# A change to a kernel

A Trainium2 kernel in Tile. Each change is traced through the code before it is run; then its result is given, and at the end why.

## The inputs

From the reference program:

~~~python
D_MODEL = 1024
BATCH = 1
SEQ = 512
DEPTH = 2
HEAD_DIM = 64
N_SB_HEADS = 4
N_MOBA_HEADS = 4
N_MLA_HEADS = 4
N_NSA_HEADS = 4
N_MEM_HEADS = 4
MEM_LEN = 256
BRANCH_W = 4 * HEAD_DIM
N_BRANCHES = 5
Q_BLOCK = 128
MOBA_BLOCK = 256
MOBA_TOPK = 3
MLA_Q_RANK = 256
MLA_KV_RANK = 128
MLA_NOPE = 64
MLA_ROPE = 32
MLA_V = 64
ROPE_THETA = 10000.0
NSA_CMP_LEN = 32
NSA_CMP_STRIDE = 16
NSA_SEL_LEN = 64
NSA_TOPN = 16
NSA_WINDOW = 512
NSA_PHI_HIDDEN = 128
N_GROUPS = 4
EXPERTS_PER_GROUP = 4
N_EXPERTS = N_GROUPS * EXPERTS_PER_GROUP
D_EXPERT = 256
TOPK_IN_GROUP = 2
DEEPNORM_ALPHA = (2.0 * DEPTH) ** 0.25
DEEPNORM_BETA = (8.0 * DEPTH) ** -0.25
LN_EPS = 1e-5
RMS_EPS = 1e-6
NEG = -1e30
BIG = 1e30
IN_TOTAL = sum(IN_SIZES)
IN_SPLITS = tuple(int(c) for c in np.cumsum(IN_SIZES)[:-1])
kernel_name = 'hybrid_gated_sparse_mixers_hmoe'
~~~

The reference program's inputs, by name, type and shape:

~~~text
x: float32 [1, 512, 1024]
mem: float32 [1, 256, 1024]
w_in: float32 [2, 1024, 2860]
g_cq: float32 [2, 256]
g_ckv: float32 [2, 128]
w_uq: float32 [2, 256, 384]
w_ukv: float32 [2, 128, 512]
nsa_pe: float32 [2, 32, 64]
w_phi_k1: float32 [2, 2048, 128]
w_phi_k2: float32 [2, 128, 64]
w_phi_v1: float32 [2, 2048, 128]
w_phi_v2: float32 [2, 128, 64]
w_mem_kv: float32 [2, 1024, 512]
w_br: float32 [2, 5, 256, 1024]
w_gate: float32 [2, 5, 1024, 1024]
b_gate: float32 [2, 5, 1024]
w_out: float32 [2, 1024, 1024]
ln1_g: float32 [2, 1024]
ln1_b: float32 [2, 1024]
w_rg: float32 [2, 1024, 4]
b_rg: float32 [2, 4]
w_re: float32 [2, 4, 1024, 4]
b_re: float32 [2, 4, 4]
w_up: float32 [2, 16, 1024, 512]
w_down: float32 [2, 16, 256, 1024]
ln2_g: float32 [2, 1024]
ln2_b: float32 [2, 1024]
~~~

## The kernel

This version passes the check below. Parts that the changes do not touch are left out, as marked.

~~~python
import math
from contextlib import ExitStack
import numpy as np
import concourse.bass as bass
import concourse.tile as tile
from concourse import mybir
F32 = mybir.dt.float32
F32R = mybir.dt.float32r
BF16 = mybir.dt.bfloat16
I32 = mybir.dt.int32
U32 = mybir.dt.uint32
AF = mybir.ActivationFunctionType
ALU = mybir.AluOpType
AX = mybir.AxisListType
P = 128
D = 1024
S = 512
# ... lines 18 to 26 left out
CAP = 112
NE = 16
DE = 256
SLOPES = [2.0 ** (-2.0 * (h + 1)) for h in range(4)]
def host_constants():
# ... lines 32 to 40 left out
        cs[:, i, :NCMP] = np.where(d >= 0, d, BIGN)
    c["cstrip"] = cs
    half = 16
    freqs = np.power(np.float32(10000.0), -np.arange(half, dtype=np.float32) / np.float32(half)).astype(np.float32)
    ang = np.arange(S, dtype=np.float32)[None, :] * freqs[:, None]
    cos, sin = np.cos(ang).astype(np.float32), np.sin(ang).astype(np.float32)
    r = np.concatenate([cos, cos, -sin, sin], 0)
    c["rope"] = np.concatenate([r, r], 0)
    m = np.zeros((P, 2, P), np.float32)
    m[:, 0] = np.eye(P)
    m[:, 1] = np.triu(np.ones((P, P)), 1)
    q = np.arange(P)
    c["mask"] = np.where(np.arange(P + 1)[None, :] <= q[:, None], 0.0, -1e30).astype(np.float32)
    c["mats"] = m
    v = np.zeros((P, 48), np.float32)
    v[:, 0] = q >= 31
    v[:, 32:48] = np.arange(16, 0, -1) / 64.0
    v[:, 8:24] = float(CAP) * np.arange(16)
    v[:, 24:28] = SLOPES
    c["vec"] = v
    c["iota"] = np.tile(np.arange(CAP, dtype=np.float32), (P, 1))
    return c
class Trunk:
    def __init__(self, tc, A, C, out, dbg=None, upto=None):
# ... lines 65 to 71 stand in the diff
    def dump(self, name, ap):
        if name in self.dbg:
            self.nc.sync.dma_start(self.dbg[name], ap)
    def sb(self, pool, shape, tag, dt=F32):
        return pool.tile(shape, dt, tag=tag, name=self.nm(tag))
    def ps(self, tag, shape=(P, 512)):
        return self.pp[tag].tile(list(shape), F32, tag=tag, name=self.nm(tag))
    def hi(self, out, in_, scale=None, eng="act"):
        nc = self.nc
        if eng == "act":
            if scale is None:
                return nc.scalar.copy(out, in_)
            elif isinstance(scale, float):
                return nc.scalar.activation(out, in_, AF.Copy, scale=scale)
            else:
                return nc.scalar.activation(out, in_, AF.Copy, scale=scale)
        else:
            if scale is None:
                return nc.vector.tensor_copy(out, in_)
            else:
                return nc.vector.tensor_scalar(out, in_, scale, None, ALU.mult)
    def lo(self, out, in_, hi, scale=None, eng="dve"):
        nc = self.nc
        e = nc.vector if eng == "dve" else nc.gpsimd
        if scale is None:
# ... lines 97 to 119 stand in the diff
        self.mm(out, al, bh, False, stop)
    def tr(self, out, in_, k=P):
        return self.nc.tensor.transpose(out, in_, self.ident[:k, :k])
    def load_w(self, src, shape, tag="rw", pool=None):
        t = self.sb(pool or self.wp, [P, 1024 if tag == "rw" else 256], tag)
        n = 1
        for x in shape:
            n *= x
        v = t[:, :n]
        if len(shape) == 2:
            v = v.rearrange("p (a b) -> p a b", a=shape[0])
        if src is not None:
            self.loaded = self.nc.sync.dma_start(v, src)
        return v
    def after(self, i):
        return self.tc.issue_after(i.ins) if i else ExitStack()
    def split_w(self, raw, tag="wh", eng="dve", pool=None, after=(None, None)):
        a, b = raw.shape[1:]
        n = a * b if tag == "bh" else 1024
        t = self.sb(pool or self.wp, [P, 2, n], tag, F32R)
        h, l = (t[:, i, : a * b].rearrange("p (a b) -> p a b", a=a) for i in range(2))
        with self.after(after[0]):
            self.hi(h, raw)
        with self.after(after[1]):
# ... lines 144 to 147 left out
    def fm_tile(self, wh, wl, M=P, N=S, x=None, cut=1):
        o = self.ps("f")
        xh, xl = (self.xh, self.xl) if x is None else x
        for c in range(cut):
            n = slice(c * N // cut, (c + 1) * N // cut)
            for k in range(KT):
                for m, (a, b) in enumerate(((wh, xh), (wh, xl), (wl, xh))):
                    self.mm(o[:M, n], a[:, k, :M], b[:, k, n], c + k + m == 0, k == KT - 1 and m == 2, skip_group_check=cut > 1)
        return o
    def fm_chunk(self, w, c0, use, n=2, cut=1):
        for j in range(n):
            h, l = self.split_w(self.load_w(self.cols(w, c0 + j * P, P), (KT, P)))
            use(j, self.fm_tile(h, l, cut=cut))
            yield
    def tm_chunk(self, w, c0, use, x=None, nt=NT, outer="k"):
        xh, xl = (self.xh, self.xl) if x is None else x
        o = [self.ps("f") for _ in range(nt // 2)]
        hl = {}
        def part(g, kk, t):
# ... lines 167 to 172 left out
            for m, (a, b) in enumerate(((xh, h), (xh, l), (xl, h))):
                self.mm(d, a[:, k, sl], b[:, kk, :], k == 0 and m == 0 and t % 2 == 0, k == KT - 1 and m == 2, skip_group_check=True)
# ... lines 175 to 179 left out
        for t in range(nt):
# ... lines 181 to 183 left out
            use(t, o[t // 2][:, 256 * (t % 2) : 256 * (t % 2) + 256])
            yield
    H2 = (slice(0, 64), slice(64, 128))
    def q_stack(self, ps, rows, scale):
        q = self.sb(self.ap, [P, S], "qk", F32R)
        other = self.H2[rows.start == 0]
# ... lines 190 to 192 left out
    def k_pair(self, ps, n=S):
        out = []
        for r in self.H2:
            other = self.H2[r.start == 0]
            t = [self.sb(self.ap, [P, S], "qk", F32R) for _ in range(S // n - 1 or 2)]
# ... lines 198 to 202 left out
            out.append((kh, kl))
        return out
    def v_split(self, ps, nh=4):
# ... lines 206 to 210 left out
    def score_block(self, i, L, passes, strip, slope=1.0, gate=None, causal=False):
# ... lines 212 to 214 left out
        n = len(passes)
        for j, (qq, kk) in enumerate(passes):
            self.mm(s[:, :L], qq(sl), kk(slice(0, L)), j == 0, j == n - 1)
        if causal:
            nc.vector.tensor_tensor(s[:, sl], s[:, sl], self.mask[:, :P], ALU.subtract)
        e = self.sb(self.ap, [P, 516], "ne")
        st = self.sb(self.ap, [P, 4], "st")
        mn = st[:, 0:1]
        if strip is not None:
            nc.vector.tensor_tensor_reduce(e[:, :L], s[:, :L], strip, slope, 3.0e38, ALU.add, ALU.min, accum_out=mn)
            src = e[:, :L]
        else:
            nc.vector.tensor_reduce(mn, s[:, :L], AX.X, ALU.min)
            src = s[:, :L]
        nc.scalar.activation(e[:, :L], src, AF.Exp, bias=mn, scale=-1.0, accum_out=st[:, 1:2])
        nc.vector.reciprocal(st[:, 2:3], st[:, 1:2])
        if gate is None:
            nc.vector.tensor_scalar(e[:, :L], e[:, :L], st[:, 2:3], None, ALU.mult)
        else:
            nc.vector.tensor_scalar(e[:, :L], e[:, :L], st[:, 2:3], gate, ALU.mult, ALU.mult)
        return e
    def to_pt(self, e, nb, dst):
        h, l = dst
        ts = []
        def turn(b):
# ... lines 240 to 252 stand in the diff
        self.nc.vector.tensor_tensor(o32[at, :], pv[0:64, :S], tmp[0:64, :], ALU.add)
    def o_split(self, o32):
        o = self.sb(self.gp, [P, 2, S], "oh", F32R)
        h, l = o[:, 0, :], o[:, 1, :]
        self.hi(h, o32)
        self.lo(l, o32, h)
        return h, l
    def o_tile(self):
        return self.sb(self.gp, [P, S], "oo")
    def pt_tiles(self):
        h = self.sb(self.ap, [P, 13 * P], "pth", F32R)
        l = self.sb(self.ap, [P, 13 * P], "ptl", F32R)
        return h, l
    def causal_dst(self, pt, i, rev=False):
        out = []
        for t in pt:
            v = t.rearrange("p (c q) -> p c q", q=P)
            a = v[:, i : i + 3 * i + 1 : 3, :]
# ... lines 271 to 277 stand in the diff
            for m, t in enumerate(pt):
                self.mm(pv[:, P * j : S], vt(j), t[:, c0 : c0 + n], start and j == 0 and m == 0, stop and j == NT - 1 and m == 1)
    def causal_head(self, passes, vt, strip=0, slope=1.0):
        pt = self.pt_tiles()
        for i in range(NT):
            L = P * (i + 1)
# ... lines 284 to 292 stand in the diff
        A = self.A
        self.mk, self.mv = [], []
        mt = [self.sb(self.ap, [P, 2, MEM], "qk", F32R) for _ in range(KT)]
        for t in range(2):
            raw = self.load_w(A["mem"][0, t * P : (t + 1) * P, :], (D,))
            for g in range(2):
                x = self.ps(("pt", "s")[t])
                for j in range(4):
                    k = 4 * g + j
                    self.tr(x[:, j * P : (j + 1) * P], raw[:, k * P : (k + 1) * P])
                for j in range(4):
                    h = mt[4 * g + j][:, 0, t * P : (t + 1) * P]
                    self.hi(h, x[:, j * P : (j + 1) * P])
                    self.lo(mt[4 * g + j][:, 1, t * P : (t + 1) * P], x[:, j * P : (j + 1) * P], h)
        yield
        x = [self._K([m[:, i] for m in mt]) for i in range(2)]
        w = A["w_mem_kv"][l]
        for _ in self.tm_chunk(w, 256, lambda t, ps: self.mv.append(self.v_split(ps)), x, 2):
            pass
        yield
        for j in range(2):
            h, lw = self.split_w(self.load_w(self.cols(w, j * P, P), (KT, P)))
            self.mk += self.k_pair(self.fm_tile(h, lw, N=MEM, x=x), MEM)
        yield
    class _K:
        def __init__(self, tiles):
            self.tiles = tiles
        def __getitem__(self, at):
            return self.tiles[at[1]][:, at[2]]
    def mem_q(self, l, cut=1):
        self.mq = []
        def use(j, ps):
            for r in self.H2:
                self.mq.append(self.q_stack(ps, r, -0.125))
        yield from self.fm_chunk(self.A["w_in"][l], 2604, use, cut=cut)
    def mem_att(self, l, out):
        for pr in range(2):
            o32 = self.o_tile()
            out.append(o32)
            for hh in range(2):
                h = 2 * pr + hh
                q, k = self.mq[h], self.mk[h]
                pt = self.pt_tiles()
                for i in range(NT):
# ... lines 337 to 348 stand in the diff
        self.sv = []
        yield from self.tm_chunk(self.A["w_in"][l], 512, lambda t, ps: self.sv.append(self.v_split(ps)), outer=outer)
    def sb_qkv(self, l):
        w = self.A["w_in"][l]
        self.sq, self.sk = [], []
        def useq(j, ps):
            for r in self.H2:
                self.sq.append(self.q_stack(ps, r, 0.125))
        def usek(j, ps):
            self.sk += self.k_pair(ps)
        yield from self.fm_chunk(w, 0, useq)
        yield from self.fm_chunk(w, 256, usek)
    def sb_att(self, l, out):
        nc = self.nc
        for pr in range(2):
            o32 = self.o_tile()
            out.append(o32)
            for hh in range(2):
                h = 2 * pr + hh
                passes = self.std_passes(self.sq[h], self.sk[h])
                pt = self.pt_tiles()
                for i in range(NT):
                    L = P * (i + 1)
                    s = self.ps("s")
                    sl = slice(i * P, L)
                    for j, (qq, kk) in enumerate(passes):
                        self.mm(s[:, :L], qq(sl), kk(slice(0, L)), j == 0, j == 1)
                    nc.vector.tensor_tensor(s[:, sl], s[:, sl], self.mask[:, 1:], ALU.add)
                    t = self.sb(self.ap, [P, 516], "ne")
                    nc.scalar.activation(t[:, :L], s[:, :L], AF.Tanh, scale=0.5)
                    nc.vector.tensor_scalar(t[:, :L], t[:, :L], -0.5, 0.5, ALU.mult, ALU.add)
                    u = self.sb(self.ap, [P, 516], "ne")
                    nc.vector.memset(u[:, L : L + 1], 1.0)
                    nc.vector.tensor_tensor_scan(u[:, :L][:, ::-1], t[:, :L][:, ::-1], self.zeros.to_broadcast([P, L]), 1.0, ALU.mult, ALU.add)
# ... lines 383 to 391 stand in the diff
        w = self.A["w_in"][l]
        self.bq, self.bk, self.bv = [], [], []
        def useq(j, ps):
            for r in self.H2:
                self.bq.append(self.q_stack(ps, r, -0.125 / SLOPES[len(self.bq)]))
        def usek(j, ps):
            self.bk += self.k_pair(ps)
        yield from self.fm_chunk(w, 768, useq)
        yield from self.fm_chunk(w, 1024, usek)
        yield from self.tm_chunk(w, 1280, lambda t, ps: self.bv.append(self.v_split(ps)))
    def moba_att(self, l, out):
        for pr in range(2):
            o32 = self.o_tile()
            out.append(o32)
# ... lines 406 to 413 stand in the diff
        nc, A = self.nc, self.A
        w = A["w_in"][l]
        SC = -(96.0 ** -0.5)
        self.lq, self.lk, self.lv = [], [], []
        cq, sq, cc = {}, {}, {}
        for j, c0 in ((2, 1792), (0, 1536), (1, 1664)):
            h, lw = self.split_w(self.load_w(self.cols(w, c0, P), (KT, P)))
            p = self.fm_tile(h, lw)
            cq[j] = self.sb(self.ap, [P, S], "mt")
            nc.scalar.copy(cq[j], p)
            sq[j] = self.sb(self.ap, [P, 516], "ne")
            nc.scalar.activation(sq[j][:, :S], p, AF.Square)
            if j == 2:
                ss = self.sb(self.ap, [P, 16], "st8")
            o = self.ps("s")
            for t in range(NT):
                self.mm(o[:, 2 * t : 2 * t + 2], sq[j][:, t * P : (t + 1) * P], self.ones[:, 0:2], True, True)
            if j == 1:
                nc.vector.tensor_tensor(ss[:, 8:16], o[:, 0:8], ss[:, 8:16], ALU.add)
            else:
                nc.vector.tensor_copy(ss[:, 0:8] if j == 2 else ss[:, 8:16], o[:, 0:8])
            if j != 0:
                yield
        raw = self.load_w(None, (KT, 44))
        nc.sync.dma_start(raw[:, :, 0:32], self.cols(w, 1920, 32))
        nc.sync.dma_start(raw[:, :, 32:44], self.cols(w, 2592, 12))
        u = self.sb(self.wp, [P, 2, 1024], "wh", F32R)
# ... lines 441 to 466 left out
        def normed(c, js):
            rb = self.ps("s")
            for t in range(NT):
                self.tr(rb[:, t * P : (t + 1) * P], rk[:, c + 2 * t : c + 2 * t + 1].to_broadcast([P, P]))
# ... lines 471 to 479 left out
        for part in range(2):
# ... lines 481 to 485 left out
            us.append(u)
        yield
        ch, cl = cc[2][:, 0, :], cc[2][:, 1, :]
        for pr in range(2):
# ... lines 490 to 492 left out
            for r in self.H2:
# ... lines 494 to 499 left out
                self.lk.append((ka, kb))
            yield
        for t in range(NT):
# ... lines 503 to 505 left out
            self.lv.append(self.v_split(vp))
# ... lines 507 to 513 left out
        for h in range(4):
# ... lines 515 to 518 left out
            qp = self.ps("f")
            for k in range(2):
                self.mm3(qp, u[:, 0, k, :], u[:, 1, k, :], cc[k][:, 0, :], cc[k][:, 1, :], k == 0, k == 1)
            qa = self.sb(self.ap, [P, S], "qk", F32R)
            qb = self.sb(self.ap, [P, S], "qk", F32R)
            self.hi(qa[0:64, :], qp[0:64, :], SC)
            self.lo(qb[0:64, :], qp[0:64, :], qa[0:64, :], SC)
            r = self.sb(self.ap, [P, S], "ot")
            r2 = self.sb(self.ap, [P, S], "ot")
            nc.vector.tensor_tensor(r[64:96, :], qp[64:96, :], self.rope[64:96, :], ALU.mult)
            nc.vector.tensor_tensor(r2[64:96, :], qp[96:128, :], self.rope[96:128, :], ALU.mult)
            nc.vector.tensor_tensor(r[64:96, :], r[64:96, :], r2[64:96, :], ALU.add)
            self.hi(qa[64:96, :], r[64:96, :], SC)
            self.lo(qb[64:96, :], r[64:96, :], qa[64:96, :], SC)
            self.lq.append((qa, qb))
            yield
    def mla_att(self, l, out):
        for pr in range(2):
            o32 = self.o_tile()
            out.append(o32)
            for hh in range(2):
                h = 2 * pr + hh
                (qa, qb), (ka, kb) = self.lq[h], self.lk[h]
                K = slice(0, 96)
# ... lines 543 to 550 stand in the diff
        nc, A = self.nc, self.A
        w = A["w_in"][l]
        pe = self.sb(self.ap, [P, 2, 2, 64], "kt")
        nc.sync.dma_start(pe[:16, :, 0, :], A["nsa_pe"][l].rearrange("(a b) d -> a b d", b=2))
        nc.sync.dma_start(pe[:16, :, 1, :], A["nsa_pe"][l].rearrange("(a b) d -> a b d", b=2))
        pep = self.ps("f")
        for b in range(2):
            self.nc.tensor.transpose(pep[:, 16 * b : 16 * b + 16], pe[:16, b, :, :].rearrange("p a d -> p (a d)"), self.ident[:16, :16])
        peT = self.sb(self.ap, [P, 32], "peT")
        nc.scalar.copy(peT, pep[:, :32])
        def tile_of(c0, c1):
            raw = self.load_w(None, (KT, P))
            nc.sync.dma_start(raw[:, :, 0:64], self.cols(w, 2208 + c0, 64))
            nc.sync.dma_start(raw[:, :, 64:128], self.cols(w, 2208 + c1, 64))
            return self.fm_tile(*self.split_w(raw))
        cmp_ps = tile_of(0, 64)
        x2 = []
        for m in range(2):
            x = self.sb(self.ap, [P, 16, 32], "ne")
            r = self.H2[m]
            for b in range(2):
                base = cmp_ps[r, :S].rearrange("p (n a b) -> p b a n", a=8, b=2)
                for half in range(2):
                    src = base[:, b, :, half : half + NCMP]
                    add = peT[r, 16 * b + 8 * half : 16 * b + 8 * half + 8].unsqueeze(2).to_broadcast([64, 8, NCMP])
                    nc.vector.tensor_tensor(x[64 * b : 64 * b + 64, 8 * half : 8 * half + 8, :NCMP], src, add, ALU.add)
            x2.append(x)
        yield
        gel = []
        for m, nm in enumerate(("w_phi_k1", "w_phi_v1")):
            hp = self.ps("f")
            for g in range(2):
                w1 = self.load_w(A[nm][l, 1024 * g : 1024 * g + 1024, :].rearrange("(a p) f -> p a f", p=P), (8, P))
                for a in range(8):
                    self.mm(hp[:, :NCMP], w1[:, a, :], x2[m][:, 8 * g + a, :NCMP], g + a == 0, g * a == 7)
# ... lines 586 to 596 left out
            gel.append(g)
            if m == 0:
                yield
        w2 = self.sb(self.ap, [P, 2, 64], "kt")
# ... lines 601 to 603 left out
        self.mm(kc[0:64, 0:32], w2[:, 0, :], gel[0][:, 1, :], True, True)
# ... lines 605 to 609 left out
        vc = self.ps("f")
        self.mm(vc[0:32, 0:64], gel[1][:, 1, :], w2[:, 1, :], True, True)
        self.vc = self.sb(self.ap, [P, 4, P], "mt", F32R)
        nc.vector.tensor_copy(self.vc.rearrange("p a b -> p (a b)"), self.zeros.to_broadcast([P, S]))
        for h in range(4):
            r = slice(32 * h, 32 * h + 32)
            self.hi(self.vc[r, h, 0:64], vc[0:32, :64])
            self.lo(self.vc[r, h, 64:128], vc[0:32, :64], self.vc[0:32, 0, 0:64])
# ... lines 618 to 620 left out
        for r in self.H2:
            kh = self.sb(self.ap, [P, S], "qk", F32R)
            kl = self.sb(self.ap, [P, S], "qk", F32R)
            for o in self.H2:
                self.hi(kh[o, :], kk[r, :S])
            for o in self.H2:
                self.lo(kl[o, :], kk[r, :S], kh[r, :])
            self.nk.append((kh, kl))
# ... lines 629 to 632 left out
        self.nv = []
        vp = self.ps("f")
        for t in range(NT):
            self.tr(vp[:, t * P : (t + 1) * P], v32[:, t * P : (t + 1) * P])
        for t in range(NT):
            self.nv.append(self.v_split(vp[:, t * P : (t + 1) * P], 2))
        yield
        self.nq = []
        def useq(j, ps):
            for r in self.H2:
                self.nq.append(self.q_stack(ps, r, -0.125 / SLOPES[len(self.nq)]))
        yield from self.fm_chunk(w, 1952, useq)
    def nsa_att(self, l, out):
        nc = self.nc
        sc = self.sb(self.ap, [P, 516], "ne")
        for g in range(2):
            s = self.ps("s")
            for ii in range(2):
                i = 2 * g + ii
                for h in range(4):
                    c = (ii * 4 + h) * 64
                    self.mm(s[:, c : c + 64], self.nq[h][:, i * P : (i + 1) * P], self.kc.rearrange("p a b -> p (a b)"), True, True)
# ... lines 655 to 661 left out
        sv = sc[:, :S].rearrange("p (x n) -> p x n", n=32)
        st = self.sb(self.ap, [P, 3, 16], "cst")
        nc.vector.tensor_reduce(st[:, 0, :], sv, AX.X, ALU.min)
        nc.vector.tensor_tensor(sv, sv, st[:, 0, :].unsqueeze(2).to_broadcast([P, 16, 32]), ALU.subtract)
        s4 = sc[:, :S].rearrange("p (i h n) -> p h i n", h=4, n=32)
        for h in range(4):
            nc.scalar.activation(s4[:, h], s4[:, h], AF.Exp, scale=-SLOPES[h])
        nc.vector.tensor_reduce(st[:, 1, :], sv, AX.X, ALU.add)
        nc.vector.reciprocal(st[:, 2, :], st[:, 1, :])
        g0 = self.gate[:, :, 0:12:3]
        nc.vector.tensor_tensor(st[:, 2, :].rearrange("p (i h) -> p i h", h=4), st[:, 2, :].rearrange("p (i h) -> p i h", h=4), g0, ALU.mult)
        nc.vector.tensor_scalar(st[:, 2, 0:4], st[:, 2, 0:4], self.vec[:, 0:1], None, ALU.mult)
        nc.vector.tensor_tensor(sv, sv, st[:, 2, :].unsqueeze(2).to_broadcast([P, 16, 32]), ALU.mult)
        pc = self.sb(self.ap, [P, 2, S], "cp", F32R)
        self.to_pt(sc, 4, [pc[:, m, :].rearrange("p (b q) -> p b q", q=P) for m in range(2)])
        for pr in range(2):
            o32 = self.o_tile()
            out.append(o32)
            for hh in range(2):
                h = 2 * pr + hh
                q = self.nq[h]
                pts = []
                for m in range(2):
                    pt = self.pt_tiles()
                    for i in range(NT):
                        e = self.score_block(i, P * (i + 1), self.std_passes(q, self.nk[m]),
                                             self.strip[:, 384 - P * i : 512], SLOPES[h], gate=self.gate[:, i, 3 * h + 1 + m : 3 * h + 2 + m])
# ... lines 689 to 701 stand in the diff
        nc, A = self.nc, self.A
        if first:
            self.mg = self.sb(self.base, [P, KT, S], "mg")
        os = [self.o_split(x) for x in o]
        for f in range(KT):
            bh, bl = self.split_w(self.load_w(A["w_br"][l, b][:, f * P : f * P + P].rearrange("(k p) f -> p k f", p=P), (2, P), "rb", self.gp), "bh", pool=self.gp)
            h, lw = self.split_w(self.load_w(self.cols(A["w_gate"][l, b], f * P, P), (KT, P)))
            gp = self.fm_tile(h, lw)
            t = self.sb(self.gp, [P, S], "gt")
            nc.scalar.activation(t, gp, AF.Tanh, bias=self.bgh[:, b * 8 + f : b * 8 + f + 1], scale=0.5)
            yield
            bp = self.ps("f")
            for k in range(2):
                self.mm3(bp, bh[:, k, :], bl[:, k, :], *os[k], k == 0, k == 1)
            m = self.mg[:, f, :]
            if first:
                nc.vector.scalar_tensor_tensor(m, t, 1.0, bp, ALU.add, ALU.mult)
            else:
                nc.vector.scalar_tensor_tensor(t, t, 1.0, bp, ALU.add, ALU.mult)
                i = nc.gpsimd.tensor_tensor(m, m, t, ALU.add)
                if l == 0 and b in (1, 2):
                    self.fill_rows(8 * b - 8 + f, i)
            yield
    def setup(self):
        nc, C = self.nc, self.C
        cp = self.cp
        def ld(name, shape, src=None, tag=None):
            t = cp.tile(shape, F32, tag=tag or name, name=tag or name)
# ... lines 730 to 763 left out
        ps = self.ps("f")
# ... lines 765 to 769 left out
    def x_tile(self, src, t, tag="f"):
        for g in range(2):
            x = self.ps(tag)
            for j in range(4):
                self.tr(x[:, j * P : (j + 1) * P], src[:, (4 * g + j) * P : (4 * g + j + 1) * P])
# ... lines 775 to 778 left out
    def weave(self, parts, order):
        for c in order:
            next(parts[c], None)
        for g in parts.values():
            for _ in g:
                pass
        self.flush()
    def start(self, l):
        A = self.A
        if l == 0:
            self.new_x()
            xs = []
            for t in range(NT):
                xs.append(self.sb(self.ap, [P, D], ("pth", "ptl", "cp", "cp")[t]))
                self.nc.sync.dma_start(xs[t], A["x"][0, t * P : (t + 1) * P, :])
            for t in range(NT):
                self.x_tile(xs[t], t, ("f", "pv")[t % 2] if t < 0 else "f")
# ... lines 796 to 800 left out
            for _ in kv:
                pass
            self.layer_cols(l)
            for _ in self.sb_v(l):
                pass
        else:
            g = dict(m=self.mem_kv(l), v=self.sb_v(l, "t"), **dict(zip("0123", self.combine(l - 1))))
            a, d = (self.hid, self.last)[self.hold]
            with self.tc.issue_after(a.ins), self.tc.issue_after(d.ins):
# ... lines 810 to 814 left out
                for c in "mv":
                    for _ in g[c]:
                        pass
                for _ in self.mem_q(l, 2):
                    pass
    def mixer(self, l):
# ... lines 821 to 823 left out
        for n, (b, att) in enumerate(seq):
            outs.append((b, []))
# ... lines 826 to 835 left out
    def fill_rows(self, n, after):
        with self.tc.issue_after(after.ins):
            self.nc.gpsimd.dma_start(self.xd[n * CAP : (n + 1) * CAP, :].rearrange("p (a c) -> p a c", c=S),
                                     self.rope[:CAP].unsqueeze(1).to_broadcast([CAP, 2, S]))
    def mean_rstd(self, st, eps=LN_EPS):
        nc = self.nc
        mv = self.sb(self.rp, [P, 4], "mv")
        nc.vector.bn_aggr(mv[:, 0:2], st)
        nc.vector.tensor_scalar(mv[:, 1:2], mv[:, 1:2], eps, None, ALU.add)
        nc.gpsimd.tensor_tensor(mv[:, 2:3], mv[:, 1:2], self.mhalf[:, 0:1], ALU.pow)
        nc.vector.tensor_scalar(mv[:, 3:4], mv[:, 0:1], -1.0, None, ALU.mult)
        return mv[:, 3:4], mv[:, 2:3]
    def ln_params(self, which, l, pool, tag):
        t = self.sb(pool, [P, 2, D], tag)
        for j, n in enumerate(("g", "b")):
            self.q(1).dma_start(t[:, j, :], self.A[f"ln{which}_{n}"][l].unsqueeze(0).to_broadcast([P, D]))
# ... lines 852 to 854 left out
    def w_out(self, l, h_dram):
# ... lines 856 to 861 left out
        def weights(n):
            while len(wt) < min(n, len(pieces)):
# ... lines 864 to 875 left out
        with tc.tile_pool(name=f"hr{l}", bufs=1, reuse_waits="tile") as hrp:
# ... lines 877 to 881 left out
            def tick(n=1):
                for x in list(todo):
                    x[0] -= n
                    while x[0] <= 0:
                        d = next(x[1], None)
                        if d is None:
                            todo.remove(x)
                            break
                        x[0] = d
            for p in range(2):
                ts = (2 * p, 2 * p + 1)
                o = {(t, half): self.ps("pv" if t % 2 and half else "f") for t in ts for half in range(2)}
                def mul(t, half, k):
# ... lines 895 to 897 left out
                    tick()
# ... lines 899 to 910 left out
                for t in ts:
                    g = self.rows_done(t, [o[t, half] for half in range(2)], hrs[t], gb, hrp)
                    for half in range(2):
# ... lines 914 to 917 left out
                        if half == 0:
                            todo.append([next(g), g])
                        else:
                            for x in todo:
                                x[0] = 0 if x[1] is g else x[0]
                            tick(0)
                    if p == 0:
                        rows(t + 2)
            while todo:
                tick()
    def rows_done(self, t, o, hr, gb, pool):
        nc = self.nc
        st = self.sb(self.rp, [P, 2, 6], "bst")
        lp = self.ps("pt")
        xT = []
        for half in range(2):
# ... lines 934 to 936 left out
            yield self.gap[0]
            xT.append(self.logits_in(hr, half, pool))
            yield 100 if half == 0 else self.gap[1]
# ... lines 940 to 969 left out
        yield self.gap[2]
# ... lines 971 to 982 left out
    def router_w(self, l, pool):
# ... lines 984 to 989 left out
        rb, tmp, sums = x[:, :20], x[:, 20:180].rearrange("p (k n) -> p k n", k=KT), x[:, 180:220]
# ... lines 991 to 998 left out
        self.mm(o[:, :40], self.ones[:, 0:1].to_broadcast([P, P]), sums, True, True)
        self.rb = self.sb(pool, [P, 2, 20], "rb")
        nc.vector.tensor_tensor(self.rb[:, 0, :], o[:, :20], rb, ALU.add)
        nc.vector.tensor_copy(self.rb[:, 1, :], o[:, 20:40])
    def logits_in(self, x, half, pool):
        xT = self.sb(pool, [P, 4, P], "h1T")
        ps = self.ps("s")
        for j in range(4):
            k = 4 * half + j
            self.tr(ps[:, j * P : (j + 1) * P], x[:, k * P : (k + 1) * P])
        self.copied = self.nc.scalar.copy(xT, ps.rearrange("p (k q) -> p k q", q=P))
        return xT
    def logits(self, o, xT, half):
        for j in range(4):
            k = 4 * half + j
            self.mm(o[:, :20], xT[:, j, :], self.wr[:, k, :], k == 0, k == KT - 1)
# ... lines 1015 to 1022 left out
        self.cb = self.sb(rp, [P, NT + 1, 16], "cb", BF16)
# ... lines 1024 to 1053 left out
    def places(self, t, mb, between=()):
# ... lines 1055 to 1057 left out
        rk = self.ps("pt")
        self.mm(rk[:, :16], self.onesb, self.cb[:, t, :], True, False)
        self.rank = self.nc.tensor.matmul(rk[:, :16], self.trib, mb, start=False, stop=True)
        slot, tmp = self.sb(rp, [P, 16], "slot"), self.sb(rp, [P, 2, 16], "rtmp")
# ... lines 1062 to 1075 left out
    def scatter(self, t):
        nc = self.nc
        for c in range(2):
# ... lines 1079 to 1083 left out
            self.scat.append(i)
    def route_rest(self):
        nc, rp = self.nc, self.rp
        V = nc.vector
        tot = self.ps("pt")
        self.mm(tot[:, :16], self.onesb, self.cb[:, NT, :], True, True)
# ... lines 1090 to 1095 left out
        w = self.sb(rp, [P, 8, NT, 2], "rw")
# ... lines 1097 to 1132 left out
    def swiglu(self, ps, pool, tag, n=P):
# ... lines 1134 to 1139 left out
    def past_capacity(self, l):
        nc, A = self.nc, self.A
        for t in range(NT):
            h1T = [self.sb(self.ap, [P, 4, P], "uw") for _ in range(2)]
            w1 = [self.sb(self.ap, [P, 512], "ne") for _ in range(2)]
            for g in range(2):
                ps = self.ps("s")
                for j in range(4):
                    self.tr(ps[:, j * P : (j + 1) * P], self.h1[:, t, (4 * g + j) * P : (4 * g + j + 1) * P])
                nc.scalar.copy(h1T[g], ps.rearrange("p (k q) -> p k q", q=P))
            for e in range(NE):
                up = self.ps("s")
                for k in range(KT):
                    nc.sync.dma_start(w1[k % 2], A["w_up"][l, e, P * k : P * k + P, :])
                    self.mm(up, h1T[k // 4][:, k % 4, :], w1[k % 2], k == 0, k == KT - 1)
                hh, au = self.sb(self.gp, [P, DE], "gt"), self.sb(self.ap, [P, 2 * DE], "uw")
                nc.scalar.activation(hh, up[:, :DE], AF.Tanh, scale=0.5)
                nc.scalar.copy(au, up[:, : 2 * DE])
                a, u = au[:, :DE], au[:, DE:]
                for x, op in ((a, ALU.mult), (a, ALU.add), (u, ALU.mult)):
                    nc.gpsimd.tensor_tensor(hh, hh, x, op)
                tp = self.ps("pv")
                for j in range(2):
                    self.tr(tp[:, j * P : (j + 1) * P], hh[:, j * P : (j + 1) * P])
                hT = self.sb(self.gp, [P, DE], "rb")
                nc.scalar.activation(hT, tp[:, :DE], AF.Copy, scale=0.5)
                y = [self.ps("s"), self.ps("s")]
                for j in range(2):
                    for half in range(2):
                        nc.sync.dma_start(w1[half], A["w_down"][l, e, P * j : P * j + P, 512 * half : 512 * half + 512])
                        self.mm(y[half], hT[:, j * P : (j + 1) * P], w1[half], j == 0, j == 1)
                for half in range(2):
                    c = slice(512 * half, 512 * half + 512)
                    x = self.sb(self.ap, [P, 512], "ne")
                    nc.scalar.activation(x, y[half], AF.Copy, scale=self.ow[:, t, e : e + 1])
                    nc.gpsimd.tensor_tensor(self.h1[:, t, c], self.h1[:, t, c], x, ALU.add)
    def load_pieces(self, l, n):
        nc, A = self.nc, self.A
        while len(self.pieces) < min(n, 6 * NE):
# ... lines 1179 to 1183 left out
            with self.after(self.held):
# ... lines 1185 to 1188 left out
            self.pieces.append(v)
# ... lines 1190 to 1192 left out
    def expert_split(self, n, after=(None, None)):
        if n not in self.hl:
            tag, pool = self.hl_slot()
            self.hl[n] = self.split_w(self.pieces[n], tag, "pool" if (n % 6 in self.pool_lo if n >= self.npre else n in self.pre_pool) else "dve", pool, after)
        return self.hl.pop(n) if n not in range(self.npre) else self.hl[n]
    def slots_one(self, out, e, t):
        self.nc.vector.tensor_scalar(out, self.iota, self.own[:, t, e : e + 1], 65536.0 - CAP * e, ALU.subtract, ALU.is_equal)
    def own_rows(self, e, ts):
        if 0 in ts:
            self.xp[e] = [self.ps("f") for _ in range(2)]
# ... lines 1203 to 1213 left out
    def expert_x(self, e):
        xh, xl = self.xT[:, e % 2, 0], self.xT[:, e % 2, 1]
        for g in range(2):
            if e in self.xp:
                x = self.xp[e][g]
            else:
                x = self.ps("s")
                for j in range(4):
                    k = 4 * g + j
                    self.tr(x[:, j * CAP : (j + 1) * CAP], self.rows_of(e)[:, k * P : (k + 1) * P], CAP)
# ... lines 1224 to 1226 left out
    def expert_up(self, l, e, j, after=(None, None)):
# ... lines 1228 to 1231 left out
        h, lw = self.expert_split(6 * e + j, after)
        up = self.up[e][:CAP]
        for kk in range(2):
            k = 2 * j + kk
            self.mm(up, xh[:, k, :], h[:, kk, :], k == 0, False)
            self.mm(up, xh[:, k, :], lw[:, kk, :], False, False)
            self.mm(up, xl[:, k, :], h[:, kk, :], False, k == KT - 1)
    def first_up(self, l):
# ... lines 1240 to 1242 left out
        for x, i in ((xh, 0), (xl, 0), (xh, 1)):
            for k in range(KT):
                self.mm(up[:CAP], x[:, k, :], w[k // 2][i][:, k % 2, :], x is xh and i == 0 and k == 0, i == 1 and k == KT - 1)
    def expert_down(self, l, e, j, hT, y):
# ... lines 1247 to 1249 left out
        for half in range(2):
            c = slice(512 * half, 512 * half + 512)
            self.mm(y[half], hT[:, 0, js], h[:, 0, c], j == 0, False)
            self.mm(y[half], hT[:, 0, js], lw[:, 0, c], False, False)
            self.mm(y[half], hT[:, 1, js], h[:, 0, c], False, j == 1)
# ... lines 1255 to 1281 left out
    def turn_kept(self):
        self.oT, w = [self.ps("s")[:CAP] for _ in range(2)], self.ps("f")
        self.ws = self.wl[:CAP, 4, 0]
        for i in range(2):
            for t in range(NT):
                self.tr(self.oT[i][:, t * P : (t + 1) * P], self.kept[:, i, t])
            for t in range(NT):
                self.mm(w[:CAP, i : i + 1], self.kept[:, i, t], self.we[:, t, i : i + 1], t == 0, t == NT - 1)
# ... lines 1290 to 1297 left out
    def expert_step(self, l, e):
        nc = self.nc
        more = e + 1 < NE
        hh = self.swiglu(self.up[e], *((self.ep, "sw") if more else (self.gp, "gt")), CAP)
        if 0 < e < NE - 1:
            self.expert_up(l, e + 1, 0)
        tp = self.ps("pv")
        for j in range(2):
            turned = self.tr(tp[:, j * CAP : (j + 1) * CAP], hh[:, j * P : (j + 1) * P], CAP)
# ... lines 1307 to 1312 left out
        y = [self.ps("pt")[:CAP], self.ps("pt")[:CAP]]
# ... lines 1314 to 1329 left out
    def keep(self, y, i, tag):
# ... lines 1331 to 1336 left out
        self.y.append((yh, yl))
        return h, r
    def last_experts(self, l, y):
        nc = self.nc
        self.nhi, self.y = 0, []
        one = [self.sb(self.gp, [P, S], "oo", F32R)[:CAP] for _ in range(2)]
# ... lines 1343 to 1345 left out
        self.ys.append(self.gather(2, [self.sb(self.ap, [P, D], "cp") for _ in range(2)]))
# ... lines 1347 to 1351 left out
        self.ys.append(self.gather(3, [x[:, 0], x[:, 1]]))
        y = self.expert_step(l, NE - 1)
        def add(t, after):
            with self.tc.issue_after(after.ins):
# ... lines 1356 to 1366 left out
    def combine(self, l):
        nc = self.nc
        gb = []
        for n in ("g", "b"):
            for half, tag in enumerate(("mt", "mt") if n == "g" else ("mt", "krh")):
                t = self.sb(self.ap, [P, 512], tag)
                nc.sync.dma_start(t, self.A[f"ln2_{n}"][l, 512 * half : 512 * half + 512].unsqueeze(0).to_broadcast([P, 512]))
                gb.append(t)
# ... lines 1375 to 1378 left out
        def parts(t):
# ... lines 1380 to 1383 left out
            for i, x in enumerate(halves):
                for j in range(2):
                    for k in range(2):
                        self.mm(ps[i], self.oT[j][:, t * P : (t + 1) * P], self.y[j][k][:, 512 * i : 512 * i + 512], j + k == 0, j + k == 2)
                    if j == 0 and self.pe_add[last]:
                        self.mm(ps[i], self.ident, x, False, False)
# ... lines 1390 to 1407 left out
    def open_gat(self, n):
        st = ExitStack()
        self.gp = self.bufs(st.enter_context(self.tc.tile_pool(name=f"gat{n}", bufs=1, reuse_waits="tile", side="right")))
# ... lines 1411 to 1415 left out
    def layer(self, l, gat, att):
# ... lines 1417 to 1420 left out
        for _ in self.gates(l, *last, False):
            pass
        gat.close()
        with tc.tile_pool(name=f"pre{l}", bufs=1, reuse_waits="tile") as pre:
            pre = self.bufs(pre)
            self.nhi, self.slot, self.pieces, self.held = 0, 0, [], None
            nrp, nre = self.BUFS["rp"], self.BUFS["re"]
            self.pre = pre
            self.slots = [(pre, "rp")] * nrp + [(self.wp, "rw")] * self.nrw
            self.w_out(l, self.A["x"][0] if l == 0 else self.hd)
            with tc.tile_pool(name=f"exp{l}", bufs=1, reuse_waits="tile") as ep:
                self.ep = self.bufs(ep)
                self.slots += [(self.ep, "re")] * nre
                self.iota = self.yb[:, 0, :CAP]
                self.oq.dma_start(self.iota, self.C["iota"])
                self.load_pieces(l, nrp + self.nrw + self.nfirst)
                i = [self.rows_in(e, nc.sync) for e in (1, 2, 3)][-1]
                with tc.issue_after(i.ins):
                    self.load_pieces(l, len(self.slots))
                self.hl = {}
                self.held = i
                for j in range(self.npre):
                    self.expert_split(j, (self.copied, self.xlo))
                y = self.experts(l)
                self.load_pieces(l, 6 * NE)
        gat, att = self.open_gat(l + 1), self.open_att(l + 1)
        self.last_experts(l, y)
        return gat, att
# ... lines 1449 to 1455 stand in the diff
    pe_add = False, True
    tags = ("pt",) * 8, ("s", "s", "f", "f", "f", "pv", "pt", "pt")
    gap, order = (3, 1, 4), "0m1mm021v3v2vc3v"
    wo_pool = ()
    neh = BUFS["eh"]
    pool_lo = (5,)
    qs = "pp"
    wq = "ssss"
    rest = 3
    orders = ('aaaqaaaaqaaaaaaaaaaaaqqa', 'gggqqgaaaaggaaaaaaggaaaaqqggggggaqqqqagagaaa', 'qaagaaggagqqaggaaaqaggaqaaaaqggaqqaaaaggqggqqggqq', 'ggqgaaaaaaaaaaagqgaaaggqagggggggqqqqgaaaaga', 'ggaaaaaaaaaggggggggaaaaaaaaaaaaaaaagaaaaaaaaaagggagg')
    x1 = 0
    class _Pool:
        def __init__(self, pool, bufs):
            self.pool, self.bufs = pool, bufs
        def tile(self, shape, dt, tag, name):
            return self.pool.tile(shape, dt, tag=tag, name=name, bufs=self.bufs.get(tag, 1))
    def bufs(self, pool):
        return self._Pool(pool, self.BUFS)
    def run(self):
        tc, nc = self.tc, self.nc
        self.cap = getattr(self, "cap", CAP)
        with ExitStack() as ctx:
            self.cp = ctx.enter_context(tc.tile_pool(name="const", bufs=1))
            self.wp = self._Pool(ctx.enter_context(tc.tile_pool(name="wts", bufs=1)), dict(rw=self.nrw, wh=self.nwh))
            self.rp = self.bufs(ctx.enter_context(tc.tile_pool(name="route", bufs=1)))
            self.base = self._Pool(ctx.enter_context(tc.tile_pool(name="base", bufs=1)), {})
            dp = ctx.enter_context(tc.tile_pool(name="rows", bufs=1, space=bass.MemoryType.DRAM))
# ... lines 1483 to 1486 left out
            for tag, n in (("f", 3), ("s", 2), ("pt", 2), ("pv", 1)):
                self.pp[tag] = ctx.enter_context(tc.tile_pool(name=f"ps_{tag}", bufs=n, space=bass.MemoryType.PSUM))
# ... lines 1489 to 1493 left out
            for l in range(DEPTH):
                gat, att = self.layer(l, gat, att)
                if self.upto == f"l{l}":
                    break
# ... lines 1498 to 1504 left out
def kernel(**inputs):
# ... lines 1506 to 1508 left out
    from concourse import mybir as _mybir
    from concourse.bass_utils import run_bass_kernel_spmd as _run
    nc = _bacc.Bacc("TRN2", target_bir_lowering=False, num_devices=1, dynamic_dma_scratch_size=4096)
    arrays, A, C = {}, {}, {}
    for name in _INS:
        a = _np.ascontiguousarray(inputs[name])
        arrays[f"in_{name}_dram"] = a
        A[name] = nc.dram_tensor(f"in_{name}_dram", a.shape, _mybir.dt.from_np(a.dtype), kind="ExternalInput").ap()
    for name, a in host_constants().items():
        arrays[f"const_{name}_dram"] = a
        C[name] = nc.dram_tensor(f"const_{name}_dram", a.shape, _mybir.dt.from_np(a.dtype), kind="ExternalInput").ap()
# ... lines 1520 to 1524 left out
~~~

## The check

Each version is built for the chip and then run in the instruction-level simulator with its race detector on. The run must end, and the outputs must be finite and agree with the reference within bounds. A version can fail by a data race, a semaphore race, a deadlock, NaN or inf, wrong values, a read of memory that it has not written, or a refusal by the build. The simulator fills memory that was never written with NaN and refuses most reads of bytes that still belong to an earlier tile. Tile gives a tile its slot at its first write; tiles of one tag take their slots in the order in which the code first writes them, while other ready work may be reordered; a deadlock over slots is found when the kernel is built.

## Change 1, to the kernel above

~~~diff
--- before.py
+++ after.py
@@ -65,7 +65,7 @@
         self.tc, self.nc, self.A, self.C, self.out = tc, tc.nc, A, C, out
         self.dbg, self.upto = dbg or {}, upto
         self.uid = 0
-        self.pend = []
+        self.pend, self.now, self.due, self.big = [], 0, 0, None
     def nm(self, s):
         self.uid += 1
         return f"{s}_{self.uid}"
@@ -97,23 +97,29 @@
             return e.tensor_tensor(out, in_, hi.bitcast(F32), ALU.subtract)
         return e.scalar_tensor_tensor(out, in_, scale, hi.bitcast(F32), ALU.mult, ALU.subtract)
     def mm(self, out, lhsT, rhs, start, stop, **kw):
-        self.nc.tensor.matmul(out, lhsT, rhs, start=start, stop=stop, **kw)
-        self.tick(rhs.shape[-1])
-    def tick(self, n):
-        if n < self.long:
+        i = self.nc.tensor.matmul(out, lhsT, rhs, start=start, stop=stop, **kw)
+        if rhs.shape[-1] >= self.long:
+            self.big = i
+            self.tick()
+    def tick(self):
+        if self.busy:
             return
-        for x in self.pend:
-            x[0] -= 1
-        if self.pend and self.pend[0][0] <= 0:
-            self.turn_next()
-    def turn_next(self):
-        x = self.pend.pop(0)
-        x[1]()
-        if self.pend:
-            self.pend[0][0] = max(self.pend[0][0], self.space)
-    def flush(self, n=0):
-        while len(self.pend) > n:
-            self.turn_next()
+        self.now += 1
+        while self.pend and max(self.pend[0][0], self.due) <= self.now:
+            if self.do_next():
+                break
+    def do_next(self):
+        _, gap, f = self.pend.pop(0)
+        self.busy = True
+        f()
+        self.busy = False
+        self.due = self.now + gap
+        return gap
+    def flush(self):
+        while self.pend:
+            self.do_next()
+    def later(self, f, gap=0, delay=0):
+        self.pend.append((self.now + delay, gap, f))
     def mm3(self, out, ah, al, bh, bl, start, stop):
         self.mm(out, ah, bh, start, False)
         self.mm(out, ah, bl, False, False)
@@ -240,13 +246,14 @@
             if b == 0:
                 ts.append(self.ps("pt"))
             t = ts[0]
-            self.tr(t[:, b * P : (b + 1) * P], e[:, b * P : (b + 1) * P])
+            with self.after(self.big if b else None):
+                self.tr(t[:, b * P : (b + 1) * P], e[:, b * P : (b + 1) * P])
             if b == nb - 1:
                 src = t[:, : nb * P].rearrange("p (b q) -> p b q", q=P)
                 self.hi(h, src)
                 self.lo(l, src, h)
         for b in range(nb):
-            self.pend.append([self.delay if b == 0 else 0, lambda b=b: turn(b)])
+            self.later(lambda b=b: turn(b), self.space if b < nb - 1 else max(1, self.gap_t - self.space * (nb - 1)), 0 if b else self.delay)
     def pv_out(self, pv, o32, at):
         tmp = self.sb(self.ap, [P, S], "ot")
         self.nc.scalar.copy(tmp[0:64, :], pv[64:128, :S])
@@ -271,7 +278,6 @@
             out.append(a)
         return out
     def causal_pv(self, pv, pt, vt, start, stop):
-        self.flush()
         for j in range(NT):
             n = S - P * j
             c0 = (j + 3 * j) * P
@@ -284,9 +290,11 @@
             e = self.score_block(i, L, passes, self.strip[:, 384 - P * i : 512] if strip == 0 else None, slope, causal=strip == 1)
             self.to_pt(e, i + 1, self.causal_dst(pt, i))
             yield
-        pv = self.ps("pv")
-        self.causal_pv(pv, pt, vt, True, True)
-        return pv
+        def out(use):
+            pv = self.ps("pv")
+            self.causal_pv(pv, pt, vt, True, True)
+            use(pv)
+        return lambda use: self.later(lambda: out(use))
     def std_passes(self, q, k):
         return [(lambda sl: q[:, sl], lambda sl, x=x: x[:, sl]) for x in k]
     def mem_kv(self, l):
@@ -337,12 +345,13 @@
                     e = self.score_block(i, MEM, self.std_passes(q, k), None)
                     self.to_pt(e, 2, [t.rearrange("p (c q) -> p c q", q=P)[:, i : i + 5 : 4, :] for t in pt])
                     yield
-                self.flush()
-                pv = self.ps("pv")
-                for j in range(2):
-                    for m in range(2):
-                        self.mm(pv[:, :S], self.mv[j][:, h, :], pt[m][:, 512 * j : 512 * j + 512], j == 0 and m == 0, j == 1 and m == 1)
-                self.pv_out(pv, o32, self.H2[hh])
+                def end(h=h, hh=hh, pt=pt, o32=o32):
+                    pv = self.ps("pv")
+                    for j in range(2):
+                        for m in range(2):
+                            self.mm(pv[:, :S], self.mv[j][:, h, :], pt[m][:, 512 * j : 512 * j + 512], j == 0 and m == 0, j == 1 and m == 1)
+                    self.pv_out(pv, o32, self.H2[hh])
+                self.later(end)
                 yield
             self.dump(f"o_mem{pr}_{l}", o32)
     def sb_v(self, l, outer="k"):
@@ -383,9 +392,11 @@
                     nc.vector.tensor_tensor(t[:, :L], u[:, 1 : L + 1], u[:, :L], ALU.subtract)
                     self.to_pt(t, i + 1, self.causal_dst(pt, i))
                     yield
-                pv = self.ps("pv")
-                self.causal_pv(pv, pt, lambda j: self.sv[j][:, h, :], True, True)
-                self.pv_out(pv, o32, self.H2[hh])
+                def end(h=h, hh=hh, pt=pt, o32=o32):
+                    pv = self.ps("pv")
+                    self.causal_pv(pv, pt, lambda j: self.sv[j][:, h, :], True, True)
+                    self.pv_out(pv, o32, self.H2[hh])
+                self.later(end)
                 yield
             self.dump(f"o_sb{pr}_{l}", o32)
     def moba_qkv(self, l):
@@ -406,8 +417,8 @@
             for hh in range(2):
                 h = 2 * pr + hh
                 q, k = self.bq[h], self.bk[h]
-                pv = yield from self.causal_head(self.std_passes(q, k), lambda j: self.bv[j][:, h, :], 0, SLOPES[h])
-                self.pv_out(pv, o32, self.H2[hh])
+                pv = yield from self.causal_head(self.std_passes(q, k), lambda j, h=h: self.bv[j][:, h, :], 0, SLOPES[h])
+                pv(lambda x, o32=o32, hh=hh: self.pv_out(x, o32, self.H2[hh]))
                 yield
             self.dump(f"o_moba{pr}_{l}", o32)
     def mla_qkv(self, l):
@@ -543,8 +554,8 @@
                 passes = [(lambda sl: qa[K, sl], lambda sl: ka[K, sl]),
                           (lambda sl: qa[K, sl], lambda sl: kb[K, sl]),
                           (lambda sl: qb[K, sl], lambda sl: ka[K, sl])]
-                pv = yield from self.causal_head(passes, lambda j: self.lv[j][:, h, :], 1)
-                self.pv_out(pv, o32, self.H2[hh])
+                pv = yield from self.causal_head(passes, lambda j, h=h: self.lv[j][:, h, :], 1)
+                pv(lambda x, o32=o32, hh=hh: self.pv_out(x, o32, self.H2[hh]))
                 yield
             self.dump(f"o_mla{pr}_{l}", o32)
     def nsa_qkv(self, l):
@@ -689,13 +700,15 @@
                         self.to_pt(e, i + 1, self.causal_dst(pt, i))
                         yield
                     pts.append(pt)
+                def end(h=h, hh=hh, pts=pts, o32=o32):
+                    pv = self.ps("pv")
+                    self.mm(pv, self.vc[:, h, :], pc[:, 0, :], True, False)
+                    self.mm(pv, self.vc[:, h, :], pc[:, 1, :], False, False)
+                    for m in range(2):
+                        self.causal_pv(pv, pts[m], lambda j, m=m: self.nv[j][:, m, :], False, m == 1)
+                    self.pv_out(pv, o32, self.H2[hh])
                 self.flush()
-                pv = self.ps("pv")
-                self.mm(pv, self.vc[:, h, :], pc[:, 0, :], True, False)
-                self.mm(pv, self.vc[:, h, :], pc[:, 1, :], False, False)
-                for m in range(2):
-                    self.causal_pv(pv, pts[m], lambda j, m=m: self.nv[j][:, m, :], False, m == 1)
-                self.pv_out(pv, o32, self.H2[hh])
+                end()
                 yield
             self.dump(f"o_nsa{pr}_{l}", o32)
     def gates(self, l, b, o, first):
@@ -1449,7 +1462,8 @@
     BUFS = dict(rb=2, bh=2, gt=2, oo=4, oh=2, qk=18, v=6, ne=3, st=6, ot=2, mt=3, cp=2, uw=3,
                 wo=5, hr=3, h1T=2, mv=2, s1=2, bst=2, sw=2, hT=2, rp=20, re=4, eh=2, rtmp=2, rbig=2, y=8)
     nrw, nwh = 4, 3
-    long, delay, space = 256, 10, 2
+    busy = False
+    long, delay, space, gap_t = 256, 12, 2, 10
     nfirst, npre = 0, 4
     pre_pool = 4,
     hold = 1
~~~

### Trace

1. The hunks in order.
- `__init__`: the pending list gains `now`, `due` and `big`.
- `mm`/`tick`/`do_next`/`flush`/`later`: only matmuls with N >= 256 tick. `big` keeps the latest such matmul. `busy` stops ticks inside a deferred call.
- `to_pt`: transposes with b >= 1 are traced under `self.after(self.big)`. They read an "ne" tile and write a "pt" PSUM tile. Turns are queued with gaps.
- `causal_pv`: its `flush()` is gone.
- `causal_head`, `mem_att`, `sb_att`, `moba_att`, `mla_att`: the PV matmuls ("pv" bank, pth/ptl reads, "ot", `o32`) become queued closures.
- `nsa_att`: a closure, but flushed and called at once.
- Constants: `delay` 12, `space` 2, `gap_t` 10. "ne" stays at 3 slots, "s" at 2, "pt" at 2, "pv" at 1.

2. Could a closure bind the wrong head? `end(h=h, hh=hh, pt=pt, o32=o32)` fixes its values, and `lambda j, h=h:` does so for moba and mla. `out(use)` closes over `pt` and `vt`, which are locals of one `causal_head` call. `self.mv`, `self.sv` and `self.bv` are read late, but `weave` ends with `self.flush()`. The bindings hold.

3. Could the PV matmuls run before the pth/ptl writes? The list is FIFO: `self.pend.pop(0)`. A head's `end` is appended after its turns and before the next head's turns. The writes are therefore traced before the reads, and the next head's first write comes after `end`. That order is kept.

4. Reentrancy: a queued `end` runs matmuls with N >= 256 while `busy` is True. `tick` returns at `if self.busy: return`, so there is no recursion and queued PV matmuls give no ticks. They still set `big`.

5. How fast does the queue drain? A block with nb = 2 has gaps 2 and `max(1, 10 - 2*1)` = 8, so 10 ticks pass between blocks. A mem block has L = 256 and two passes, which gives 2 ticks. The `fm_tile` of one `fm_chunk` step gives 8*3 = 24 ticks. Attention alone therefore queues blocks five times faster than it drains them. The former code flushed at the end of each mem head, so at most 4 blocks were pending there. That flush is removed.

6. Mem attention by hand. The first order string, `'aaaqaaaaqaaaaaaaaaaaaqqa'`, has 20 a and 4 q. This matches mem (4 heads of 4 blocks plus an end) with `sb_qkv` (2+2 steps). The lines of `mixer` that pass it are left out, so this match is read from the counts. Call the blocks e1..e16, with `now` counted from 0.
- aaa: e1, e2, e3 queued at 2, 4, 6, ready at 14, 16, 18.
- q, ticks 7..30: e1 turns at 14 and 16 (due 24), e2 at 24 and 26 (due 34).
- aaaa: e4 at 32, `end` of head 0, e5 at 34 (e3.b0 runs at 34), e6 at 36 (e3.b1 at 36, due 44).
- q, ticks 37..60: e4 at 44 and 46. At 54 `end` runs with gap 0, then e5.b0; e5.b1 at 56, due 64.
- The twelve a: e7 at 62; e8 at 64 (e6.b0); `end`; e9 at 66 (e6.b1, due 74); e10 at 68; e11 at 70; e12 at 72; `end`; e13 at 74 (e7.b0, due 76); e14 at 76 (e7.b1); e15; e16.

So e7.b1 is traced inside the second score matmul of block 14, just after `self.big = i`. Its edge points to the matmul that writes s14.

7. Is that edge harmless? "ne" has `ne=3` in `BUFS`. With e1..e6 transposed, e7, e8 and e9 hold the three slots. e10's first write is `nc.scalar.activation(e[:, :L], src, AF.Exp, ...)`, since `strip` is None; it needs one of those three released. e7 is released only after its b1 transpose. e8 and e9 have b1 transposes traced later still, under a later or equal `big`.

8. Does s14 depend on e10? The "s" pool has `("s", 2)`. s10 is read by e10's Exp, so it is not released until e10 is written. s12 needs the slot of s10 (s11 holds the other, and e11 also waits for an "ne" slot, after e10). s14 in turn comes after s12 in the order of first writes of tag "s". The circle is: e10 write -> e7 release -> e7.b1 transpose -> (edge) s14 matmul -> s12 -> s10 release -> e10 write.

9. Can the scheduler reorder out of it? Without the edge it could: the transposes of e7 read finished data and are ready work, which explains why a backlog was survivable before. `issue_after` records an ordering edge to `big`, on the same engine, so the transpose may not go ahead of s14. First writes of one tag also keep code order. No legal order is left.

10. Could `ap` give "ne" more slots? `open_att` is in left-out lines, as are any overrides. `bufs()` takes its counts from `BUFS`, and `ne=3` stands in the diff context. With 4 slots, e11 would wait on e7; s11 would stay held and s13 would need its slot. s14 follows s13, so the circle remains.

11. Does the failure hang on the mem order alone? In `nsa_att` a head has 8 blocks and 12 ticks of its own before its flush. The last order string has sixteen a in a row. The `flush()` at the end of a head in that run traces any leftover turns with `big` at the head's last score matmul, s8. If blocks 2 to 8 are pending there, e2.b1 waits for s8. With e2..e4 in the slots, e5 waits for e2, and s7 waits for s5. The form is the same, though how much of the backlog the gate steps drain first was not counted.

12. Other new accesses. `big` is None before the first long matmul, and `after` returns an empty `ExitStack` then. The transposes write only "pt" tiles, and the "pv" tiles come one at a time in FIFO order, with `pv_out` reading each inside the same closure. No new operand type appears, and no race is visible.

13. Weighing: the values and bindings hold. The circle of step 8 follows from the removed head flush, the 10-tick spacing and the new edge to the latest score matmul. It does not depend on timing, because it consists of slots and order edges, so it would be found at build. The remaining doubt lies in the left-out lines of `mixer` and `open_att`. The forecast is a deadlock over the "ne" and "s" slots.

Verdict before the run: it deadlocks (chance of passing: 12 in 100).

### Result

The version deadlocked.

~~~text
DeadlockException: Deadlock detected!
Tile cb_3167_16164 (needed by I-16165, InstMemset from kernel.py::1037) is waiting for a slot of tag 'cb' of pool 'route' (bufs=1); all of that tag's slots are held by cb_1046_5426.
Tile kt_669_3501 (needed by I-3502, InstDMACopy from kernel.py::612) is waiting for a slot of tag 'kt' of pool 'att0' (bufs=1); all of that tag's slots are held by kt_579_3068.
Tile rb_292_1586 (needed by I-1587, InstDMACopy from kernel.py::138) is waiting for a slot of tag 'rb' of pool 'gat0' (bufs=2); all of that tag's slots are held by rb_219_1232, rb_244_1340.
Tile bh_220_1234 (needed by I-1235, InstTensorCopy from kernel.py::83) is waiting for a slot of tag 'bh' of pool 'gat0' (bufs=2); all of that tag's slots are held by bh_181_1025, bh_188_1070.
Tile pt_155_911 (needed by I-912, InstMatmult from kernel.py::128) is waiting for a slot of tag 'pt' of pool 'ps_pt' (bufs=2); all of that tag's slots are held by pt_136_825, pt_154_896.
Tile ne_131_814 (needed by I-817, InstActivation from kernel.py::235) is waiting for a slot of tag 'ne' of pool 'att0' (bufs=3); all of that tag's slots are held by ne_112_761, ne_125_796, ne_128_805.
Tile pth_119_779 (needed by I-901, InstTensorCopy from kernel.py::83) is waiting for a slot of tag 'pth' of pool 'att0' (bufs=1); all of that tag's slots are held by pth_93_679.
Tile s_139_833 (needed by I-834, InstMatmult from kernel.py::100) is waiting for a slot of tag 's' of pool 'ps_s' (bufs=2); all of that tag's slots are held by s_130_811, s_135_822.
Tile wh_222_1239 (needed by I-1240, InstTensorCopy from kernel.py::83) is waiting for a slot of tag 'wh' of pool 'wts' (bufs=3); all of that tag's slots are held by wh_190_1075, wh_194_1107, wh_199_1143.
Tile rw_294_1591 (needed by I-1592, InstDMACopy from kernel.py::138) is waiting for a slot of tag 'rw' of pool 'wts' (bufs=4); all of that tag's slots are held by rw_221_1237, rw_246_1345, rw_271_1464, rw_283_1531.
[cut]
~~~

## Trying a fix

Step 8 found this circle; the waiter is block 12, not 10. ne_112 is e7, ne_125 and ne_128 e10 and e11, ne_131 e12; s_139 is s14, behind s_130 and s_135. The `self.big` edge on e7.b1 closes it; removing that edge cures it wherever `big` points.

~~~diff
--- before.py
+++ after.py
@@ -247,6 +247,5 @@
                 ts.append(self.ps("pt"))
             t = ts[0]
-            with self.after(self.big if b else None):
-                self.tr(t[:, b * P : (b + 1) * P], e[:, b * P : (b + 1) * P])
+            self.tr(t[:, b * P : (b + 1) * P], e[:, b * P : (b + 1) * P])
             if b == nb - 1:
                 src = t[:, : nb * P].rearrange("p (b q) -> p b q", q=P)
~~~

Block 7's second transpose can then issue before s14, so ne_112 frees for ne_131 and both "s" slots move again. The queued turns, their gaps and the deferred PV closures stay. Each remaining "pt", "pth" and "pv" wait points to an earlier block. The risk is another slot circle in a left-out order, such as "v" or "qk" tiles waiting for a deferred `end`. A pass is likely. Chance of passing: 80 in 100.

The patched version passed the check.

The run confirms that removing the edge lets the build order every tile and that the outputs agree; the patched version was not run on a chip. The patch cures the fault and keeps the queue, its gaps and the deferred PV closures. It gives up the spacing of later transposes behind a long matmul. `self.big = i` is left with no printed reader and could go too. That left-out orders hold no other circle rested on unseen lines before the run.

## Why change 1 failed

The rule comes from the check's text and the code: tiles of one tag take slots in order of first write, and `issue_after` adds an edge that the scheduler may not cross. An edge to the latest matmul is therefore safe only if that matmul needs no slot whose release waits, directly or through other tiles, for the held-back instruction. Before the change the transposes carried no such edge, so they were ready work that could go first, and the `flush()` at each mem head's end kept the backlog to four blocks.

On a chip. The build stops while the instructions are being ordered, so no program exists and nothing reaches a chip.

The trace in hindsight. Steps 5, 6 and 9 hold and decided it; step 6's tick count matches the ids.

Step 7 is false at "e7, e8 and e9 hold the three slots": the holders are blocks 7, 10 and 11. The b1 transposes of blocks 8 and 9 fall at ticks 86 and 96, likely tied to `fm_tile` matmuls that could run early. The blocked Exp is therefore the twelfth block's, not "e10's".

Step 8's "s12 needs the slot of s10" is likewise not the link: block 14's score tile waits for the slot of block 12's.

Step 10's "the circle remains" fails on these holders: with four slots block 13 would wait, and block 14's score tile could take block 12's slot (not run).

Step 6 guessed the order string, and the ids support it. Step 11's `nsa_att` case was not counted and stays unsettled as a second circle; the patched version drops the edge that it would need and keeps that flush.

To carry over. When a deferred instruction is given an order edge to the latest matmul, check whether that matmul needs a slot that is freed only after the deferred instruction has run, and recount which tiles hold the slots at that point.
